# A change to a kernel

A Trainium2 kernel in raw Bass. Each change is traced through the code before it is run; then its result is given, and at the end why.

## The inputs

From the reference program:

~~~python
D_MODEL = 2048
BATCH = 1
SEQ = 256
DEPTH = 1
MIX_WIDTH = D_MODEL
DIFF_WIDTH = MIX_WIDTH // 2
MLA_WIDTH = MIX_WIDTH - DIFF_WIDTH
DH_DIFF = 64
DV_DIFF = 2 * DH_DIFF
H_DIFF = DIFF_WIDTH // DV_DIFF
QK_NOPE = 128
QK_ROPE = 64
QK_HEAD = QK_NOPE + QK_ROPE
V_MLA = 128
H_MLA = MLA_WIDTH // V_MLA
Q_LORA = 512
KV_LORA = 256
ROPE_THETA = 10000.0
D_FF = ((8 * D_MODEL + 3 * 256 - 1) // (3 * 256)) * 256
REL_BUCKETS = 32
REL_MAX_DIST = 128
Q_BLOCK = 128
EPS = 1e-6
Q_DIFF_COLS = H_DIFF * 2 * DH_DIFF
K_DIFF_COLS = H_DIFF * 2 * DH_DIFF
V_DIFF_COLS = H_DIFF * DV_DIFF
IN_COLS = Q_DIFF_COLS + K_DIFF_COLS + V_DIFF_COLS + Q_LORA + KV_LORA + QK_ROPE
N_MEM = 256
BRANCH_W = 1024
N_BRANCH = 3
CHUNK = 128
SG_GROUPS = 8
SG_GROUP_W = BRANCH_W // SG_GROUPS
SSM_GROUP_W = 16
SSM_GROUPS = BRANCH_W // SSM_GROUP_W
SSM_STATE = 64
XA_HEADS = 4
XA_HEAD_DIM = BRANCH_W // XA_HEADS
N_IN = 7 * BRANCH_W + N_BRANCH * D_MODEL
DT_MIN = 1e-3
DT_MAX = 1e-1
EIG_CLIP = 1e-4
def setup_inputs(seed=0):
    out = dict(first_inputs(seed))
    for name, value in second_inputs(seed + 1).items():
        if name != "x":
            out[name + "_2"] = value
    return out
def setup_inputs(seed=0):
    import zlib
    import numpy as np
    out = dict(_drawn_inputs(seed))
    spreads = {}
    factors = {'g_norm1': 8.0,
     'g_q_diff': 8.0,
     'g_k_diff': 8.0,
     'lambda_vecs': 8.0,
     'g_subln': 23.774,
     'g_q_a': 8.0,
     'g_kv_a': 8.0,
     'g_q_mla': 8.0,
     'g_k_mla': 8.0,
     'g_norm2': 7.068,
     'mem_norm_g_2': 41.711,
     'sg_ln_g_2': 42.456,
     'sg_ln_b_2': 64.0,
     'ssm_a_re_2': 64.0,
     'ssm_a_im_2': 26.352,
     'ssm_log_dt_2': 27.616,
     'ssm_b_re_2': 35.032,
     'ssm_b_im_2': 37.008,
     'ssm_c_re_2': 36.416,
     'ssm_c_im_2': 37.72,
     'glu_w_2': 27.0,
     'glu_b_2': 64.0,
     'pre_norm_g_2': 4.963,
     'post_norm_g_2': 8.0,
     'sg_w_2': 2.723,
     'sg_b_2': 8.0,
     'ssm_d_2': 8.0}
    for name, (base, spread) in spreads.items():
        noise = np.random.default_rng([zlib.crc32(name.encode()), seed]).standard_normal(out[name].shape)
        drawn = base * np.exp(spread * noise) if base else spread * noise
        out[name] = __import__('jax').numpy.asarray(drawn.astype(out[name].dtype))
    for name, factor in factors.items():
        out[name] = (out[name] * factor).astype(out[name].dtype)
    return out
~~~

## The kernel

This version passes the check below. Parts that the changes do not touch are left out, as marked.

~~~python
from contextlib import ExitStack, contextmanager
import numpy as np
import concourse.bass as bass
from concourse import mybir
F32 = mybir.dt.float32
F32R = mybir.dt.float32r
ALU = mybir.AluOpType
ACT = mybir.ActivationFunctionType
AXX = mybir.AxisListType.X
P = 128
SEQ = 256
TT = SEQ // P
D = 2048
KD = D // P
W = 512
EPS = 1e-6
HD = 8
# ... lines 18 to 21 left out
SLOTS = 4
# ... lines 23 to 29 left out
ROUND = 12582912.0
ROWS = {}
_at = 0
for _name, _n in (("c", 16), ("g_norm1", 16), ("g_norm2", 16), ("mem_g", 16), ("pre_g", 16),
                  ("g_q_a", 4), ("g_kv_a", 2), ("g_subln", 1), ("g_q_diff", 1), ("g_k_diff", 1),
                  ("g_q_mla", 1), ("g_k_mla", 1), ("sg_b", 8), ("ssm_d", 8)):
    ROWS[_name] = (_at, _n)
    _at += _n
NROWS = _at
WIDE_ROWS = {"c": "c", "g_norm1": "g_norm1", "g_norm2": "g_norm2", "mem_g": "mem_norm_g_2", "pre_g": "pre_norm_g_2"}
ROW_DMAS = len(ROWS) - len(WIDE_ROWS) + 2
# ... lines 41 to 56 stand in the diff
TAU = 64
PHASE_BLOCKS = SEQ // TAU
LEAD = 4
DOWN2 = 40
MEM_UNITS = 4 * (D // 2 // P)
MEM_ORDER = "bbbbbbbb" + "gggg" + "bbg" * 24 + "bbgbbg" + "bbbb" + "gg" + "bbbb"
MEM_SUMS = {9: 0, 17: 1, 25: 2}
DOWN1_END = 64 + 10 + 32 + 6 * 16 + 4 * 12
XG_END, BR0_END, BR2_END, GLU_END, F_END, OUT_END = 112, 160, 208, 216, 264, 296
TILES = (["bx0", "bx1", "bx2", "bx3", "B0", "B1", "B2", "B3", "C0", "C1", "C2", "C3", "G0", "G1", "z0", "z1", "z2", "z3",
          "read0", "q0", "q1", "s0", "w0", "s1", "q2", "o0", "w1", "s2", "q3", "o1", "w2", "s3", "o2", "w3", "o3", "read1",
# ... lines 68 to 73 left out
class Place:
    SERIES = ("raw", "ring", "fold", "unit", "block", "chunk", "ada", "head", "norm", "tanh", "high", "link")
    def __init__(self, engine, name, link):
        self.engine, self.name, self.sem = engine, name, link
        self.n = dict.fromkeys(self.SERIES, 0)
        self.i, self.per = None, {}
    def at(self, series, ahead=0):
        v = self.n[series] + ahead
        return v if self.i is None or not self.per.get(series) else self.i * self.per[series] + v
# ... lines 83 to 97 left out
    def loop(self, key, count, **per):
        if self.sem is not None:
            per["link"] = LINKS.get((self.name, key), 0)
        before = dict(self.n)
        with self.engine.Fori(0, count) as i:
# ... lines 103 to 105 left out
        for s in self.SERIES:
# ... lines 107 to 109 left out
            self.n[s] = before[s] + count * per.get(s, 0)
def build(nc, t, out):
    ctx = ExitStack()
    with ctx:
        def sb(name, shape, dt=F32, stack=ctx):
            return stack.enter_context(nc.sbuf_tensor(name, shape, dt))
# ... lines 116 to 118 left out
        raw = sb("raw", [P, SLOTS, 2, W])
# ... lines 120 to 144 left out
        rope = sb("rope", [P, 2, TT, 32])
# ... lines 146 to 157 left out
        with ExitStack() as ph:
# ... lines 159 to 167 left out
            rb_rows = sb("rb_rows", [32, HD], stack=ph)
# ... lines 169 to 173 left out
        with ExitStack() as ph:
            proj = sb("proj", [P, TT, IN1], stack=ph)
            qm = proj[:, :, 0:1536]
            kvm = proj[:, :, 1536:3584]
            kpe = proj[:, :, 3840:3904]
# ... lines 179 to 182 left out
            k_pe = sb("k_pe", [P, TT, 64], stack=ph)
            pe_gain = sb("pe_gain", [P, 2, 64], stack=ph)
            rtmp = sb("rtmp", [P, TT, HD, 32], stack=ph)
            q_pe = sb("q_pe", [P, TT, HD, 64], stack=ph)
# ... lines 187 to 190 left out
            bias_t = sb("bias_t", [P, HD, TT, SEQ], stack=ph)
# ... lines 192 to 239 left out
        def sums_of(g):
            if g == 9:
                return turned[:, :, :].rearrange("p a n -> p (a n)")
            return acc_b[:, :] if g < BY_RING and g % 2 == 0 else acc_a
        def sum_bank(g):
            return 7 if g == BY_RING else 6
        psum = ctx.enter_context(nc.psum_tensor("psum", [P, 8, W], F32))
        line_dram = nc.dram_tensor("rel_line", (HD, P, W), F32, kind="Internal").ap()
# ... lines 248 to 252 left out
        raw_used, hi_ready, units_multiplied = sem("raw_used"), sem("hi_ready"), sem("units_multiplied")
# ... lines 254 to 260 left out
        act_link, dve_link, pool_link = sem("act_link"), sem("dve_link"), sem("pool_link")
# ... lines 262 to 264 left out
        mem_scaled, x_scaled, comb_set = sem("mem_scaled"), sem("x_scaled"), sem("comb_set")
# ... lines 266 to 272 left out
        head_out, head_scaled, head_oT, head_high, head_done = (sem("head_" + n) for n in ("out", "scaled", "oT", "high", "done"))
# ... lines 274 to 296 left out
        def _(sp):
# ... lines 298 to 305 left out
            def load_mem(seg, src):
                for kind in seg:
                    if kind == "b":
                        load("b")
# ... lines 310 to 315 left out
            def load(seg, src=None):
                for kind in seg:
                    k, c = pl.n["fold"] % KD, pl.n["fold"] // KD * AW
                    if kind == "b":
                        s = pl.slot("ring", RING)
                        sp.wait_ge(ring_used, pl.at("ring", 1))
                        sp.dma_start(ring[:, s, :], views["w_ada"][:, k, c:c + AW]).then_inc(ring_landed[s], 16)
                        pl.step("ring")
                        pl.step("fold")
                        continue
                    s = pl.slot("raw", SLOTS)
                    if pl.i is None and pl.n["raw"] < MEM_UNITS + SLOTS:
                        sp.wait_ge(mem_used, pl.at("raw", 1))
                    else:
                        sp.wait_ge(raw_used, pl.at("raw", 1))
                    if kind == "a":
                        sp.dma_start(raw[:, s, :, :].rearrange("p a n -> p (a n)"),
                                     views["w_ada"][:, k, c:c + AW]).then_inc(landed[s], 16)
                        pl.step("fold")
                    else:
                        name, k, c, width = next(src)
                        sp.dma_start(raw[:, s, :, 0:width], views[name][:, k:k + 2, bass.ds(c, width)]).then_inc(landed[s], 16)
                    pl.step("raw")
            def first_weights():
                for name, c in (("xa_wk", 0), ("xa_wv", 0), ("xa_wk", W), ("xa_wv", W)):
                    for k in range(0, KD, 2):
                        yield name, k, c, W
                for b in IN_ORDER:
                    for k in range(0, KD, 2):
                        yield "w_in", k, b * W, in_width(b)
            ahead = first_weights()
            load_mem(MEM_ORDER, ahead)
            load("gggg" + N0, ahead)
# ... lines 349 to 360 stand in the diff
                load(D_SEGS[b], walk("w_out", 0, b * W, W))
            for b in range(4):
                load(S1 + S1, walk("w_gate", 0, b * W, W))
                load(S0 + S0, walk("w_up", 0, b * W, W))
            with pl.loop("ffn", 2, raw=16) as i:
                load(S0 + S0, walk("w_gate", 0, (i + 4) * W, W))
                load(S0 + S0, walk("w_up", 0, (i + 4) * W, W))
            with pl.loop("down", 2, raw=24) as i:
                load("g" * 12, walk("w_down", 0, i * 2 * W, W))
                load("g" * 12, walk("w_down", 0, i * 2 * W + W, W))
            with pl.loop("ffn2", 5, raw=16) as i:
                load(S0 + S0, walk("w_gate", 0, (i + 6) * W, W))
                load(S0 + S0, walk("w_up", 0, (i + 6) * W, W))
            with pl.loop("down2", 2, raw=20) as i:
                load("g" * 10, walk("w_down", 24, i * 2 * W, W))
                load("g" * 10, walk("w_down", 24, i * 2 * W + W, W))
            for part in (3, 1, 0, 2, 5, 4, 6):
                for b in range(2):
                    load(S0 + S0, walk("w_in_2", 0, part * BW + b * W, W))
            for b in range(4):
                load(S0 + S0, walk("w_in_2", 0, 7 * BW + b * W, W))
                load(S0, walk("w_branch", 0, b * W, W))
            with pl.loop("branch2", 4, raw=12) as i:
                load(S0 + S0, walk("w_in_2", 0, i * W + (7 * BW + 2 * D), W))
                load(S0, walk("w_branch", 16, i * W, W))
            for b in range(2):
                load(S0, walk("glu_w", 0, b * W, W))
            with pl.loop("branch1", 4, raw=12) as i:
                load(S0 + S0, walk("w_in_2", 0, i * W + (7 * BW + D), W))
                load(S0, walk("w_branch", 8, i * W, W))
            with pl.loop("w_out_2", 2, raw=16) as i:
                load(S0 + S0, walk("w_out_2", 0, i * 2 * W, W))
                load(S0 + S0, walk("w_out_2", 0, i * 2 * W + W, W))
# ... lines 394 to 399 left out
        def _(pe):
            pl = Place(pe, "pe", None)
            pe.sem_inc(units_multiplied, SLOTS)
            pe.sem_inc(raw_used, SLOTS + MEM_UNITS)
# ... lines 404 to 409 left out
            pe.sem_inc(head_done, 2)
# ... lines 411 to 431 left out
            def multiply(seg):
                for kind in seg:
                    if kind != "g":
                        pl.step("fold")
                        pl.step("ring" if kind == "b" else "raw")
                        continue
                    pl.step("raw")
                    b, u, units, width = pl.slot("block", 2), state["u"], state["units"], state["width"]
                    if u == 0:
                        pe.wait_ge(pair_taken[b], pl.at("block", 0) // 2 + 1 if pl.i is None else taken_value(b))
                    pe.wait_ge(raw_used, pl.at("raw", SLOTS))
                    s = pl.slot("unit", SLOTS)
                    for a in range(TT):
                        for kk in range(2):
                            k = state["tile"] + 2 * u + kk
                            cut = slice(a * P, (a + 1) * P)
                            for n, (x, w) in enumerate(((state["hi"], w_hi), (state["lo"], w_hi), (state["hi"], w_lo))):
                                last = pe.matmul(pair(b)[:, a, 0:width], x[:, k, cut], w[:, s, kk, 0:width],
                                                 start=(u == 0 and kk == 0 and n == 0),
                                                 stop=(u == units - 1 and kk == 1 and n == 2))
                    last.then_inc(units_multiplied, 1)
                    pl.step("unit")
                    state["u"] += 1
                    if state["u"] == units:
                        pl.step("block")
            def taken_value(b):
                return pl.i * (pl.per["block"] // 2) + (pl.n["block"] // 2 + 1)
            def sum_ada():
                g = pl.n["ada"]
                if g < BY_RING:
                    pe.wait_ge(ring_used, RING + KD * (g + 1))
                elif g in RING_AGAIN:
                    pe.wait_ge(ring_used, RING + KD * BY_RING + RING_AGAIN[g])
                else:
                    pe.wait_ge(raw_used, pl.at("raw", SLOTS))
                pe.wait_ge(ada_taken, pl.at("ada", 1))
                at = sums_of(g)
                if g // 2 in (2, 5):
                    for j in range(2):
                        last = pe.matmul(psum[:, 6 + j, :], ones[:, :], at[:, j * W:(j + 1) * W], start=True, stop=True)
                else:
                    for j in range(8):
                        last = pe.matmul(psum[:, sum_bank(g), j:j + 1], at[:, j * P:(j + 1) * P], ones[:, 0:1], start=True, stop=True)
                last.then_inc(ada_summed, 1)
                pl.step("ada")
# ... lines 477 to 487 left out
            def multiply_mem(units):
                for _ in range(units):
# ... lines 490 to 502 left out
                    if n + 1 in MEM_SUMS:
                        sum_ada()
            def turn_and_multiply(x, kinds, ready=None, between=None):
# ... lines 506 to 513 left out
                for u in range(8):
                    pe.wait_ge(chunks_taken, 2 + before + u + 1)
                    multiply(kinds[u] if isinstance(kinds, list) else kinds)
# ... lines 517 to 538 left out
            multiply(MEM_ORDER.replace("g", ""))
            sum_ada()
# ... lines 541 to 551 left out
            def turn_latent(k, n):
                pe.wait_ge(c_scaled, 1)
                for j in range(k, k + n, 2):
                    turn([proj[:, a, 3072 + (j + jj) * P:3072 + (j + jj + 1) * P] for jj in range(2) for a in range(TT)])
            for n in range(1, 8):
                begin(x_hi, x_lo, 0, 8, in_width(IN_ORDER[n]))
                seg = B7 if n < 7 else G8
                if n == 7:
                    break
                if n == 1:
                    turn_steps()
                    for k in range(0, 8, 2):
                        multiply(seg[2 * k:2 * k + 4])
                        turn([k_tok[:, a, (k + j) * P:(k + j + 1) * P] for j in range(2) for a in range(TT)])
                    continue
                multiply(seg[:8])
                if n == 4:
                    turn_latent(4, 2)
                multiply(seg[8:])
                if n == 3:
                    turn_latent(0, 4)
                if n in (2, 4, 6):
                    sum_ada()
# ... lines 575 to 593 left out
            multiply(G8[:3])
            turn_first()
            multiply(G8[:2])
            score_first()
            multiply(G8[:3])
# ... lines 599 to 605 left out
            def weigh(s, wT, value, h, bank):
                pe.wait_ge(head_wT_taken, h)
                pe.wait_ge(head_done, h)
# ... lines 609 to 633 left out
                    last.then_inc(head_scored, 1)
            def weigh_diff(i):
                for s in range(2):
                    turn_weights(s, lg[:, s, 0, :], head_mixed, pl.at("head", s + 1))
                for s in range(2):
                    weigh(s, stT[:, s, 1, :], lambda kt: proj[:, kt, i * 256 + 2048 + s * P:i * 256 + 2048 + (s + 1) * P],
                          pl.at("head", s + 1), 4 * s + 3)
            def turn_out_diff():
                for s in range(2):
                    turn_out(s, staged[:, s, 4:6, :], pl.at("head", s + 1), 4 * s + 3)
# ... lines 644 to 650 stand in the diff
            turn_diff(2)
            pe.wait_ge(pair_taken[1], pl.n["block"] // 2 + 1)
            score_diff(2)
            for i in range(HD // 2):
                weigh_diff(i)
                if i < HD // 2 - 2:
                    turn_diff(4)
                elif i == HD // 2 - 1:
                    first_latent()
                turn_out_diff()
                if i < HD // 2 - 2:
                    score_diff(4)
                pl.step("head", 2)
            pe.wait_ge(head_done, pl.at("head", 0))
            for b in range(1, 3):
                begin(c_hi, c_lo, 0, 2)
                multiply(C_Q[b])
            for b in range(4):
                begin(c_hi, c_lo, 4, 1)
                multiply("g")
            banks_free()
            def turn_mla(ahead):
                for s in range(2):
                    pe.wait_ge(head_staged, pl.at("head", ahead + s + 1))
                    for j in range(4):
                        last = pe.transpose(psum[:, 4 * s, j * P:(j + 1) * P], staged[:, s, j, :], ident[:, :])
                    if s:
# ... lines 678 to 692 left out
                        if a:
                            last.then_inc(head_scored, 1)
            def weigh_mla(i):
                for s in range(2):
                    turn_weights(s, lg[:, s, 0, :], head_exp, pl.at("head", s + 1))
                for s in range(2):
                    weigh(s, stT[:, s, 1, :], lambda kt: kvm[:, kt, i * 512 + s * 256 + P:i * 512 + (s + 1) * 256],
                          pl.at("head", s + 1), 4 * s + 1)
            def turn_out_mla():
                for s in range(2):
# ... lines 703 to 730 stand in the diff
                if b % 2:
                    sum_ada()
            def turn_hidden(n):
                pe.wait_ge(hidden_set, n)
                turn_all(hid, 4)
            def ffn_body(seg, n=None, last=False):
                begin(x_hi, x_lo, 0, 8)
                multiply(seg)
                multiply(seg)
                if n is not None:
                    turn_hidden(n)
                if last:
                    sum_ada()
                begin(x_hi, x_lo, 0, 8)
                multiply(S0 + S0)
            turn_and_multiply(xn, "ga", lambda u: pe.wait_ge(xn_set, 2 if u < 2 else 4))
            begin(x_hi, x_lo, 0, 8)
            multiply(S0 + S0)
# ... lines 749 to 753 left out
            multiply("gg")
            turn_hidden(6)
            multiply(G8)
            operand_ready()
            multiply("gg")
            for b in range(1, 4):
                begin(f_hi, f_lo, 0, 12)
                multiply("g" * 12)
# ... lines 762 to 778 left out
            def up_to(u):
                while pl.n["unit"] - first < u:
# ... lines 781 to 784 left out
                    elif at >= F_END:
                        if (at - F_END) % 8 == 0:
                            begin(m_hi, m_lo, 0, 8)
                    elif at < XG_END:
                        if at % 8 == 0:
                            begin(x_hi, x_lo, 0, 8)
                    elif BR2_END <= at < GLU_END:
                        if at % 4 == 0:
                            begin(yb_hi, yb_lo, 0, 4)
                    else:
# ... lines 795 to 797 left out
                        elif c == 8:
                            begin(yo_hi, yo_lo, 0, 4)
                    multiply("g")
# ... lines 801 to 997 left out
            for a in range(TT):
                cut = slice(a * P, (a + 1) * P)
                for i in range(SLOTS):
                    s = (pl.n["unit"] + i) % SLOTS
                    if a == 0:
                        pe.wait_ge(raw_used, pl.at("raw", SLOTS) + i + 1)
# ... lines 1004 to 1013 left out
        def _(act):
# ... lines 1015 to 1023 left out
            def split(seg, width=W):
                for kind in seg:
                    if kind == "g":
                        s, r = pl.slot("unit", SLOTS), pl.slot("raw", SLOTS)
                        act.wait_ge(landed[r], pl.landed())
                        act.wait_ge(units_multiplied, pl.at("unit", 1))
                        act.activation(w_hi[:, s, :, 0:width], raw[:, r, :, 0:width], ACT.Copy).then_inc(hi_ready, 1)
                        pl.step("unit")
                    pl.step("raw")
# ... lines 1033 to 1052 left out
            def high_and_split(hi, kinds, scale=None, shift=None):
                for k in range(0, KD, 2):
                    high(hi[:, k:k + 2, :], scale and [scale(k), scale(k + 1)], shift and [shift(k), shift(k + 1)], 4 + k // 2 % 4)
                    split(kinds)
# ... lines 1057 to 1060 left out
            def copy_out(dst, beyond, width=W):
                p = pl.slot("block", 2)
                act.wait_ge(units_multiplied, pl.at("unit", SLOTS - beyond))
                act.activation(dst, pair(p)[:, :, 0:width], ACT.Copy).then_inc(pair_taken[p], 1)
                pl.step("block")
# ... lines 1066 to 1123 left out
            for k in range(0, KD, 2):
                high(x_hi[:, k:k + 2, :], [comb[:, 0, k + j:k + j + 1] for j in range(2)], [mod_cols[:, 0, k + j:k + j + 1] for j in range(2)],
                     4 + k // 2 % 4)
                split("g" if k < 12 else "gg" if k == 12 else "")
# ... lines 1128 to 1131 left out
            def cols_of(b):
                return proj[:, :, b * W:b * W + in_width(b)]
# ... lines 1134 to 1136 left out
            def square_latent():
                for slot, lo, hi in ((3, 3072, 3584), (4, 3584, 3840)):
                    for a in range(TT):
                        last = act.activation(squares[:, a, 0:hi - lo], proj[:, a, lo:hi], ACT.Square, accum_out=stats[:, slot, a:a + 1])
# ... lines 1141 to 1143 left out
            def square_heads(a):
                act.activation(squares[:, a, :], proj[:, a, 0:D], ACT.Square).then_inc(qk_squared, 1)
# ... lines 1146 to 1150 left out
            def begin_diff(ahead):
                for s in range(2):
                    act.wait_ge(head_turned, pl.at("head", ahead + s + 1))
                    bank = 4 * s if ahead or s else 7
                    act.activation(stT[:, s, 0, 0:SEQ], psum[:, bank, 0:SEQ], ACT.Identity, scale=col("g_q_diff"))
                    act.activation(stT[:, s, 0, SEQ:2 * SEQ], psum[:, bank, SEQ:2 * SEQ], ACT.Identity,
                                   scale=col("g_k_diff")).then_inc(head_taken, 1)
# ... lines 1158 to 1167 left out
            for n in range(1, 8):
                width = in_width(IN_ORDER[n])
                split(S0, width)
                copy_out(cols_of(IN_ORDER[n - 1]), 4, in_width(IN_ORDER[n - 1]))
# ... lines 1172 to 1178 left out
                if n == 6:
                    evicted()
                    square_heads(0)
                    split("gg", width)
                    square_heads(1)
                    split("gg", width)
                    continue
                if n == 7:
                    split("gg", width)
                    begin_diff(0)
                    split("gg", width)
                    weights_diff(0)
                    continue
                split(S0, width)
                if n == 4:
                    high_latent(4)
            copy_out(cols_of(IN_ORDER[7]), 0)
# ... lines 1196 to 1198 left out
                for s in range(2):
                    take_weights(s, stT[:, s, 1, :], pl.at("head", s + 1))
                for s in range(2):
                    act.wait_ge(head_out, pl.at("head", s + 1))
                    for a in range(TT):
                        last = act.activation(staged[:, s, 4 + a, :], psum[:, 4 * s + 3, a * P:(a + 1) * P], ACT.Square,
                                              scale=P ** -0.5, accum_out=stats[:, 5 + s, a:a + 1])
                    last.then_inc(norm_asked, 1)
            def high_diff(i):
                for s in range(2):
# ... lines 1209 to 1226 stand in the diff
            act.wait_ge(head_done, pl.at("head", 2))
            def square_q(half):
                evicted()
                for a in range(TT):
                    cut = slice(half * 768, (half + 1) * 768)
                    act.activation(squares[:, a, cut], qm[:, a, cut], ACT.Square).then_inc(latent_squared, 1)
                pl.step("norm")
            def square_k(half):
                evicted()
                for a in range(TT):
# ... lines 1237 to 1254 stand in the diff
                for s in range(2):
                    act.wait_ge(head_turned, pl.at("head", ahead + s + 1))
                    act.activation(stT[:, s, 0, 0:SEQ], psum[:, 4 * s, 0:SEQ], ACT.Identity, scale=col("g_q_mla"))
                    last = act.activation(stT[:, s, 0, SEQ:2 * SEQ], psum[:, 4 * s, SEQ:2 * SEQ], ACT.Identity, scale=col("g_k_mla"))
                    if s:
                        last = act.activation(turned[:, 0, :], psum[:, 3, :], ACT.Copy)
                    last.then_inc(head_taken, 1)
            def weights_mla(ahead):
                for s in range(2):
                    act.wait_ge(head_max, pl.at("head", ahead + s + 1))
# ... lines 1265 to 1274 left out
                    act.activation(x_hi[:, i * 2 + 8 + s:i * 2 + 9 + s, :], psum[:, 4 * s + 1, 256:512].unsqueeze(1),
                                   ACT.Copy).then_inc(head_high, 1)
            begin_mla(0)
            begin_mla(2)
            weights_mla(0)
            for i in range(HD // 2 - 1):
                take_weights_mla()
                weights_mla(2)
                if i < HD // 2 - 2:
                    begin_mla(4)
# ... lines 1285 to 1291 stand in the diff
                act.wait_ge(x1_block, done)
                for a in range(TT):
                    last = act.activation(to[a], x1[:, a, b * W:(b + 1) * W], ACT.Square, accum_out=part_sums[:, a, b:b + 1])
                pl.link(last)
                act.sem_inc(x1_squared, 1)
# ... lines 1297 to 1306 stand in the diff
            all_multiplied()
            high_and_split(x_hi, "ga", lambda k: comb[:, 1, k:k + 1], lambda k: mod_cols[:, 2, k:k + 1])
            def high_hidden(at):
                for k in range(2):
                    high(f_hi[:, bass.ds(at + 2 * k, 2), :])
            def ffn_body(seg, at=None):
                split(seg + seg + S0)
                if at is not None:
                    high_hidden(at)
                    act.wait_ge(chunks_turned, pl.at("chunk", 0))
                tanh_out(hid[:, :, :], 4)
                split(S0)
            split(S0)
            tanh_out(hid[:, :, :], 4)
            split(S0)
# ... lines 1322 to 1328 left out
            split(S0 + "gg")
            high_hidden(20)
            split("g" * 42)
# ... lines 1332 to 1339 left out
            def up_to(u):
                split("g" * (first + u + LEAD - pl.n["unit"]))
# ... lines 1342 to 1546 left out
            for b in range(4):
                split("g" * max(0, first + min(F_END + 8 * b + 8 + LEAD, OUT_END) - pl.n["unit"]))
# ... lines 1549 to 1563 left out
        def _(dve):
            pl = Place(dve, "dve", dve_link)
            link = pl.link
            def work(seg, width=W):
                for kind in seg:
                    r = pl.slot("raw", SLOTS)
                    if kind == "g":
                        s = pl.slot("unit", SLOTS)
                        dve.wait_ge(hi_ready, pl.at("unit", 1))
                        dve.tensor_tensor(w_lo[:, s, :, 0:width], raw[:, r, :, 0:width], w_hi[:, s, :, 0:width].bitcast(F32),
                                          ALU.subtract).then_inc(raw_used, 1)
                        pl.step("unit")
                    else:
                        g, k = pl.n["fold"] // KD, pl.n["fold"] % KD
                        to, c = sums_of(g), c_act[:, 2, k:k + 1]
                        if kind == "b":
                            s = pl.slot("ring", RING)
                            src = ring[:, s, :]
                            dve.wait_ge(ring_landed[s], 16 * (pl.n["ring"] // RING + 1))
                            dve.wait_ge(ring_used, pl.at("ring", RING))
                            before = g - 1 if g < BY_RING or g == 9 else g
                        else:
                            src = raw[:, r, :, :].rearrange("p a n -> p (a n)")
                            dve.wait_ge(landed[r], pl.landed())
                            dve.wait_ge(raw_used, pl.at("raw", SLOTS))
                            before = g
                        if k:
                            last = dve.scalar_tensor_tensor(to, src, c, to, ALU.mult, ALU.add)
                        else:
                            if before > 0:
                                dve.wait_ge(ada_summed, before)
                            last = dve.tensor_scalar(to, src, c, None, ALU.mult)
                        pl.step("fold")
                        if kind == "b":
                            last.then_inc(ring_used, 1)
                            pl.step("ring")
                            continue
                        last.then_inc(raw_used, 1)
                    pl.step("raw")
            def take_ada(g):
                dve.wait_ge(ada_summed, g + 1)
                if g // 2 in (2, 5):
                    c = g % 2 * AW
                    row = gate_row[:, c:c + AW].rearrange("p (a n) -> p a n", a=2)
                    dve.tensor_tensor(row, psum[:, 6:8, :], row, ALU.add).then_inc(ada_taken, 1)
                else:
                    m, c = {0: 0, 1: 1, 3: 2, 4: 3}[g // 2], g % 2 * 8
                    dve.tensor_tensor(mod_cols[:, m, c:c + 8], psum[:, sum_bank(g), 0:8], b_cols[:, 8 * g:8 * g + 8], ALU.add).then_inc(ada_taken, 1)
# ... lines 1612 to 1669 left out
            take_ada(0)
# ... lines 1671 to 1674 left out
            take_ada(1)
# ... lines 1676 to 1698 left out
            take_ada(2)
# ... lines 1700 to 1702 left out
            take_ada(3)
# ... lines 1704 to 1709 left out
            def scale_latent():
                dve.wait_ge(norm_given, pl.at("norm", 2))
                for slot, lo, hi in ((3, 3072, 3584), (4, 3584, 3840)):
                    for a in range(TT):
                        last = dve.tensor_scalar(proj[:, a, lo:hi], proj[:, a, lo:hi], stats[:, slot, a:a + 1], None, ALU.mult)
                last.then_inc(c_scaled, 1)
                pl.step("norm", 2)
            def sum_heads(a):
                dve.wait_ge(qk_squared, a + 1)
                last = dve.tensor_reduce(head_stats[:, a * 32:a * 32 + 32], squares[:, a, :].rearrange("p (g n) -> p g n", n=64), AXX, ALU.add)
                if a == 1:
                    last.then_inc(norm_asked, HD // 2)
            heads_given = pl.n["norm"] + 2
            qk_scale = head_stats[:, :].rearrange("p (a g) -> p a g", a=TT)
            def stage_diff(i, s, ahead=0):
# ... lines 1725 to 1727 left out
                for n in range(2):
                    h = 2 * (i + ahead) + s
                    src = proj[:, :, 1024 * n + P * h:1024 * n + P * (h + 1)].rearrange("p a (c d) -> p a c d", c=2)
# ... lines 1731 to 1744 left out
            for n in range(1, 8):
                seg, width = B7 if n < 7 else G8, in_width(IN_ORDER[n])
                if n == 1:
                    work(seg[:4])
# ... lines 1749 to 1753 left out
                    work(seg[4:8])
                    plain([(mem_kT[:, 0:2, :].rearrange("p k t -> p (k t)"), 0, W)])
                    work(seg[8:12])
                    plain([(mem_kT[:, 2:4, :].rearrange("p k t -> p (k t)"), 0, W)])
                    work(seg[12:])
                    plain([(mem_kT[:, 4:6, :].rearrange("p k t -> p (k t)"), 0, W)])
                    continue
                if n == 7:
                    sum_heads(0)
                    work("gg")
                    sum_heads(1)
                    take_ada(6)
                    work("gg")
                    stage_diff(0, 0)
                    stage_diff(0, 1)
                    work("gg")
# ... lines 1770 to 1775 left out
                if n == 2:
                    work(seg[:4], width)
                    plain([(mem_kT[:, 6:8, :].rearrange("p k t -> p (k t)"), 0, W)])
                    work(seg[4:], width)
                    continue
                work(seg[:8], width)
# ... lines 1782 to 1785 left out
                if n in (3, 5):
                    take_ada(4 + (n - 3) // 2)
                work(seg[8:], width)
# ... lines 1789 to 1791 left out
            def take_out(s, h, from_turned, dst, src):
                dve.wait_ge(head_high, h)
                dve.tensor_tensor(dst, src.unsqueeze(1), from_turned, ALU.subtract).then_inc(head_done, 1)
# ... lines 1795 to 1810 left out
                    dve.wait_ge(norm_given, pl.at("norm", s + 1))
                    for a in range(TT):
                        last = dve.tensor_scalar(staged[:, s, 4 + a, :], psum[:, 4 * s + 3, a * P:(a + 1) * P],
                                                 stats[:, 5 + s, a:a + 1], None, ALU.mult)
                    last.then_inc(head_scaled, 1)
            def end_diff(i):
                for s in range(2):
                    h = slice(i * 2 + s, i * 2 + s + 1)
                    take_out(s, pl.at("head", s + 1), x_hi[:, h, :].bitcast(F32), x_lo[:, h, :], turned[:, s, 0:SEQ])
                pl.step("norm", 2)
# ... lines 1821 to 1842 stand in the diff
                at = (slice(None),) * (len(x.shape) - 1)
                x1, x2, d1, d2 = x[at + lo], x[at + hi], dst[at + lo], dst[at + hi]
                dve.tensor_tensor(d1, x1, cos, ALU.mult)
                dve.tensor_tensor(d2, x2, cos, ALU.mult)
                link(dve.tensor_tensor(tmp, x2, sin, ALU.mult))
                link(dve.tensor_tensor(d1, d1, tmp, ALU.subtract))
                link(dve.tensor_tensor(tmp, x1, sin, ALU.mult))
                link(dve.tensor_tensor(d2, d2, tmp, ALU.add))
            q4 = qm.rearrange("p a (h n) -> p a h n", n=192)[:, :, :, P:192]
            gain_q = pe_gain[:, 0:1, :].unsqueeze(1).to_broadcast([P, TT, HD // 2, 64])
            wide = [rope[:, n, :, :].unsqueeze(2).to_broadcast([P, TT, HD // 2, 32]) for n in range(2)]
            def stats_of(first, half):
                return head_stats[:, first:first + 16].rearrange("p (a h) -> p a h", a=TT)[:, :, 4 * half:4 * half + 4]
            def sum_q(half):
                dve.wait_ge(latent_squared, 2 * half + 2)
                for a in range(TT):
                    last = dve.tensor_reduce(stats_of(0, half)[:, a, :],
                                             squares[:, a, half * 768:(half + 1) * 768].rearrange("p (h n) -> p h n", n=192), AXX, ALU.add)
                last.then_inc(norm_asked, 1)
            def rotate_q(half):
                heads = slice(4 * half, 4 * half + 4)
                link(dve.tensor_tensor(q4[:, :, heads, :], q4[:, :, heads, :], gain_q, ALU.mult))
                rotate(q_pe[:, :, heads, :], q4[:, :, heads, :], rtmp[:, :, heads, :], wide[0], wide[1])
            def sum_k(half):
                dve.wait_ge(latent_squared, 4 + 2 * half + 2)
                for a in range(TT):
                    last = dve.tensor_reduce(stats_of(16, half)[:, a, :], lg[:, a, half, :].rearrange("p (h n) -> p h n", n=P), AXX, ALU.add)
                link(last)
                for a in range(TT):
# ... lines 1872 to 1891 stand in the diff
            k_by = head_stats[:, 16:32].rearrange("p (a h) -> p a h", a=TT)
            def finish_scores(h, s, scale):
                dve.wait_ge(head_scored, h)
                link(dve.tensor_reduce(small[:, s, 0:2], psum[:, 4 * s + 2, :].rearrange("p (a k) -> p a k", a=TT), AXX, ALU.max,
                                       negate=True))
                dve.tensor_scalar(small[:, s, 0:2], small[:, s, 0:2], scale, None, ALU.mult).then_inc(head_max, 1)
            def stage_mla(i, ahead):
                for s in range(2):
                    h = i * 2 + ahead + s
                    if s == 0 and h:
                        dve.wait_ge(head_turned, HD + h)
# ... lines 1903 to 1908 left out
                    dve.tensor_tensor(staged[:, 1, 4:6, part], k_pe[:, :, :], hk.to_broadcast([P, TT, 64]),
# ... lines 1910 to 1928 left out
                    h = slice(i * 2 + 8 + s, i * 2 + 9 + s)
                    take_out(s, pl.at("head", s + 1), x_hi[:, h, :].bitcast(F32), x_lo[:, h, :], psum[:, 4 * s + 1, 256:512])
            stage_mla(0, 0)
            stage_mla(0, 2)
            work("aa")
            max_mla(0)
            sum_q(1)
            sum_k(1)
            work("aa")
            rotate_q(1)
# ... lines 1939 to 1957 stand in the diff
            scale_mla()
            work("gg")
            end_mla(HD // 2 - 1)
            pl.step("head", 2)
            def add_gated(b, beyond, signal=True):
                p = pl.slot("block", 2)
                cut = slice(b * W, (b + 1) * W)
                dve.wait_ge(units_multiplied, pl.at("unit", SLOTS - beyond))
                gate = gate_row[:, cut].unsqueeze(1).to_broadcast([P, TT, W])
                dve.tensor_tensor(xn[:, :, cut], pair(p), gate, ALU.mult).then_inc(pair_taken[p], 1)
# ... lines 1968 to 1972 left out
            for b in range(4):
                seg = D_SEGS[b]
                work(seg[4 if b == 0 else 0:8])
                if b == 1:
                    dve.wait_ge(x1_in, 16)
                if b > 0:
                    add_gated(b - 1, seg[:8].count("g"))
                work(seg[8:])
                if b == 2:
                    take_ada(8)
            add_gated(3, 0)
            take_ada(9)
# ... lines 1985 to 1987 left out
            def sum_parts(slot, sem, count):
                dve.wait_ge(sem, count)
# ... lines 1990 to 2020 left out
            def ffn_body(seg, at=None, g=None):
                work(seg)
                if at is not None:
                    up_hidden(4)
                work(seg + S0)
# ... lines 2026 to 2028 left out
                if g is not None:
                    take_ada(g)
# ... lines 2031 to 2040 left out
            work("gg")
            low_hidden(20)
            work("gg" + S0)
# ... lines 2044 to 2163 left out
            def take_low(name, k, count, hi=yo_hi, lo=yo_lo):
                n = TILE[f"{name}{k}"]
                dve.wait_ge(tile_high, count)
# ... lines 2167 to 2476 left out
        def _(pool):
# ... lines 2478 to 2497 left out
            for k, name in enumerate(("cos", "sin")):
                pool.dma_start(rope[:, k, :, :], tok_view(t[name])).then_inc(small_in, 16)
            pool.dma_start(side[:, :], t["side"]).then_inc(side_in, 16)
            def inverse_root(slot, width, count, at=0):
                pool.wait_ge(norm_asked, pl.at("norm", 1))
                v = (head_stats if slot is None else stats[:, slot])[:, at:at + width]
                pl.link(pool.tensor_scalar(v, v, 1.0 / count, EPS, ALU.mult, ALU.add))
# ... lines 2505 to 2508 left out
            pool.tensor_copy(rb_wide[:, :].rearrange("p (h j) -> p h j", h=HD),
                             rb_rows[:, :].unsqueeze(2).to_broadcast([32, HD, P // HD])).then_inc(heads_spread, 1)
# ... lines 2511 to 2514 left out
            pool.dma_start(line_dram.rearrange("h (j r) n -> (h j) r n", r=HD),
                           rb_line[:, :].unsqueeze(1).to_broadcast([P, HD, W])).then_inc(line_out, 16)
# ... lines 2517 to 2523 left out
            for a in range(TT):
                pool.dma_start(bias_t[:, :, a, :],
                               bass.AP(line_dram.tensor, SEQ - 1 - a * P, [[W - 1, P], [P * W, HD], [1, SEQ]])).then_inc(bias_in, 16)
            by_pair = head_stats[:, :].rearrange("p (a n g) -> p a n g", a=TT, n=2)
            for pair_ in range(HD // 2):
# ... lines 2529 to 2532 left out
            with pl.loop("diff", HD // 2, norm=2) as i:
# ... lines 2534 to 2548 left out
            pool.wait_ge(head_done, 2 + 16)
# ... lines 2550 to 2640 left out
def kernel(**inputs):
# ... lines 2642 to 2646 left out
    for name, value in inputs.items():
# ... lines 2648 to 2650 left out
        elif name == "w_branch_2":
            a = a.reshape(-1, D)
        elif name != "rel_bias":
# ... lines 2654 to 2665 left out
~~~

## The check

Each version is built for the chip and then run in the instruction-level simulator with its race detector on. The run must end, and the outputs must be finite and agree with the reference within bounds. A version can fail by a data race, a semaphore race, a deadlock, NaN or inf, wrong values, a read of memory that it has not written, or a refusal by the build. The simulator fills memory that was never written with NaN and refuses most reads of bytes that still belong to an earlier tile.

## Change 1, to the kernel above

~~~diff
--- before.py
+++ after.py
@@ -41,16 +41,15 @@
 SMALL_DMAS = 8
 S0 = "gggg"
 S1 = "gagagaga"
-A8 = "aaaaaaaa"
-A4 = "aaaa"
+A2 = "aa"
 A12 = "aaaaaaaaaaaa"
-C_Q = ("gaga", "gaga", "gg")
+C_Q = ("gg", "ggaaaa", "gg")
 IN_ORDER = (6, 7, 0, 1, 2, 3, 4, 5)
 G8 = "gggggggg"
 B2 = "bbg" * 8
 B7 = "gbgbgbgbgbgbgbg"
 N0 = "gbgbgbgbgbgbgg"
-D_SEGS = ("gggggggg", "gbgbgbgbgbgbgbgb", "ggggbbgbgbbgbg", "gbgbgbgbgbgbgg")
+D_SEGS = ("ggggaa" + "gaa" * 4, "gbgbgbgbgbgbgbg", "gbgbgbgbgbgbgbg", "gbgbgbgbgbgbgg")
 RING_AGAIN = {8: 4, 9: 20}
 BY_RING = 7
 QUARTERS = 4
@@ -349,12 +348,11 @@
             for b in range(1, 6):
                 load(B7, ahead)
             load("gbgbgb" + "g" * 9, ahead)
-            load(A8)
             for b in range(3):
                 load(C_Q[b], walk("w_q_b", 0, b * W, W))
             for b in range(4):
                 load("g", walk("w_kv_b", 0, b * W, W))
-            load(A4 + A12)
+            load(A2 + A12)
             for b in range(4):
                 if b == 1:
                     sp.wait_ge(head_done, 2 + 16)
@@ -644,7 +642,6 @@
             def first_latent():
                 begin(c_hi, c_lo, 0, 2)
                 multiply(C_Q[0])
-            multiply(A8)
             pe.wait_ge(pair_taken[0], (pl.n["block"] + 1) // 2 + 1)
             pe.wait_ge(chunks_taken, pl.at("chunk", 2))
             pe.wait_ge(head_max, 2)
@@ -703,28 +700,29 @@
                     turn_out(s, scaled_mla[:, s, :, :], pl.at("head", s + 1), 4 * s + 1)
             def first_out():
                 pe.wait_ge(head_exp, pl.at("head", 2))
-                multiply(A12)
+                multiply(A12[10:])
                 begin(x_hi, x_lo, 0, 8)
                 multiply("gg")
             turn_mla(0)
             score_mla(0)
             turn_mla(2)
             score_mla(2)
-            multiply(A4)
-            sum_ada()
+            multiply(A2 + A12[:10])
             for i in range(HD // 2):
                 weigh_mla(i)
                 if i < HD // 2 - 2:
                     turn_mla(4)
+                elif i == HD // 2 - 2:
+                    sum_ada()
                 elif i == HD // 2 - 1:
                     first_out()
                 turn_out_mla()
                 if i < HD // 2 - 2:
                     score_mla(4)
                 pl.step("head", 2)
-            multiply("ggggg")
+            multiply(D_SEGS[0][2:-3])
             pe.wait_ge(head_done, pl.at("head", 0))
-            multiply("g")
+            multiply(D_SEGS[0][-3:])
             for b in range(1, 4):
                 begin(x_hi, x_lo, 0, 8)
                 multiply(D_SEGS[b])
@@ -1209,18 +1207,18 @@
                     act.wait_ge(head_oT, pl.at("head", s + 1))
                     pl.link(act.activation(turned[:, s, 0:SEQ], psum[:, 4 * s + 3, 256:512], ACT.Identity, scale=comb[:, 2, 0:1]))
                     act.activation(x_hi[:, i * 2 + s:i * 2 + s + 1, :], turned[:, s, 0:SEQ].unsqueeze(1), ACT.Copy).then_inc(head_high, 1)
-            split(A8)
             begin_diff(2)
             for i in range(HD // 2 - 1):
                 square_out()
+                if i < HD // 2 - 2:
+                    begin_diff(4)
                 weights_diff(2)
                 high_diff(i)
-                if i < HD // 2 - 2:
-                    begin_diff(4)
                 pl.step("head", 2)
                 pl.step("norm", 2)
             split(C_Q[0])
             square_out()
+            split(C_Q[1])
             high_diff(HD // 2 - 1)
             pl.step("head", 2)
             pl.step("norm", 2)
@@ -1237,18 +1235,20 @@
                     k = kvm[:, a, half * 1024:(half + 1) * 1024].rearrange("p (h n) -> p h n", n=256)[:, :, 0:P]
                     act.activation(lg[:, a, half, :].rearrange("p (h n) -> p h n", n=P), k, ACT.Square).then_inc(latent_squared, 1)
                 pl.step("norm")
-            for b in range(1, 3):
-                split(C_Q[b])
-                copy_out(proj[:, :, (b - 1) * W:b * W], 2)
+            copy_out(proj[:, :, 0:W], 2)
+            split(C_Q[2])
+            copy_out(proj[:, :, W:2 * W], 2)
+            split("g")
             square_q(0)
             split("g")
-            copy_out(proj[:, :, 2 * W:3 * W], 1)
+            copy_out(proj[:, :, 2 * W:3 * W], 2)
+            split("g")
             square_q(1)
-            for b in range(1, 4):
-                split("g")
-                copy_out(proj[:, :, (b + 2) * W:(b + 3) * W], 1)
-                if b == 2:
-                    square_k(0)
+            copy_out(proj[:, :, 3 * W:4 * W], 2)
+            split("g")
+            copy_out(proj[:, :, 4 * W:5 * W], 2)
+            square_k(0)
+            copy_out(proj[:, :, 5 * W:6 * W], 1)
             copy_out(proj[:, :, 6 * W:7 * W], 0)
             square_k(1)
             def begin_mla(ahead):
@@ -1285,7 +1285,7 @@
                 high_mla(i)
                 pl.step("head", 2)
             take_weights_mla()
-            split(A4 + A12 + S0)
+            split(A2 + A12 + S0)
             high_mla(HD // 2 - 1)
             pl.step("head", 2)
             def square_block(b, done, to):
@@ -1297,10 +1297,10 @@
             spare = [x1_spare[:, a, :] for a in range(TT)]
             for b in range(4):
                 seg = D_SEGS[b]
-                split("g" * (seg[:8].count("g") - (4 if b == 0 else 0)))
+                split(seg[4 if b == 0 else 0:8].replace("b", ""))
                 if b:
                     square_block(b - 1, b, spare)
-                split("g" * seg[8:].count("g"))
+                split(seg[8:].replace("b", ""))
             pl.step("block", 4)
             square_block(3, 4, spare)
             pl.step("norm")
@@ -1821,22 +1821,21 @@
             pl.step("norm", HD // 2)
             for s in range(2):
                 stage_diff(0, s, 1)
-            work("aa")
             mix_diff(0)
             for i in range(HD // 2 - 1):
                 if i < HD // 2 - 2:
                     for s in range(2):
                         stage_diff(i, s, 2)
-                work("a")
                 scores_diff(i, 2)
                 scale_diff()
-                work("a")
                 mix_diff(2)
                 end_diff(i)
                 pl.step("head", 2)
             work(C_Q[0])
             scale_diff()
+            work(C_Q[1][:4])
             end_diff(HD // 2 - 1)
+            work(C_Q[1][4:])
             pl.step("head", 2)
             def rotate(dst, x, tmp, cos, sin):
                 lo, hi = (slice(0, 32),), (slice(32, 64),)
@@ -1872,20 +1871,20 @@
                     k = stats_of(16, half)[:, a, :]
                     last = dve.tensor_scalar(k, k, head_stats[:, 32 + a:33 + a], None, ALU.add)
                 last.then_inc(norm_asked, 1)
-            work(C_Q[1] + C_Q[2])
+            work(C_Q[2])
             dve.wait_ge(pe_in, 32)
-            sum_q(0)
-            work("g")
-            rotate_q(0)
-            work("g")
             link(dve.tensor_tensor(k_pe[:, :, :], kpe, kpe, ALU.mult))
             link(dve.tensor_reduce(head_stats[:, 32:34], k_pe[:, :, :], AXX, ALU.add))
             link(dve.tensor_tensor(kpe, kpe, pe_gain[:, 1:2, :].to_broadcast([P, TT, 64]), ALU.mult))
+            rotate(k_pe[:, :, :], kpe, rtmp[:, :, 0, :], rope[:, 0, :, :], rope[:, 1, :, :])
             work("g")
-            rotate(k_pe[:, :, :], kpe, rtmp[:, :, 0, :], rope[:, 0, :, :], rope[:, 1, :, :])
+            sum_q(0)
+            work("gg")
+            rotate_q(0)
             work("g")
             pl.step("block", 7)
             sum_k(0)
+            work(A2)
             dve.wait_ge(norm_given, pl.at("norm", 2))
             pl.step("norm", 2)
             q_by = head_stats[:, 0:16].rearrange("p (a h) -> p a h", a=TT)
@@ -1939,19 +1938,21 @@
             sums_mla(0)
             for i in range(HD // 2 - 1):
                 if i == 2:
-                    work("aaaa")
+                    work("a")
                 max_mla(2)
                 if i == 0:
                     dve.wait_ge(norm_given, pl.at("norm", 2))
                     pl.step("norm", 2)
                     stage_mla(0, 4)
-                    take_ada(BY_RING)
-                work("a")
+                if i < 2:
+                    work("a")
                 scale_mla()
                 sums_mla(2)
                 if i == 0:
                     stage_mla(1, 4)
                 work("aa" if i else "a")
+                if i == 2:
+                    take_ada(BY_RING)
                 end_mla(i)
                 pl.step("head", 2)
             work("gg")
~~~

### Trace

1. Hunks in diff order.
- Constants: `A8`, `A4` become `A2`; `C_Q` is ("gg","ggaaaa","gg"); `D_SEGS[0]` gains ten `a`, the next two get seven `b` each. This touches raw slots, ring, `acc_a`, `raw_used`, `ring_used`.
- SP: `load(A8)` removed, `A4 + A12` becomes `A2 + A12`.
- PE: `multiply(A8)` removed; `sum_ada()` for group 7 moves into the MLA loop at i=2 (PSUM bank 7); D_SEGS[0] is sliced `[2:-3]`, `[-3:]`.
- ACT: `begin_diff(4)` goes before `weights_diff(2)`; `split(C_Q[1])` comes earlier; latent copies and squares are reordered; D_SEGS splits are sliced.
- DVE: `a` folds are redistributed; k_pe rotation precedes sum_q(0); `take_ada(BY_RING)` moves to i=2.

2. Do the fold counts still agree? Old `a`: 8+4+4+12 = 28; old `b` in D_SEGS: 8+6+6 = 20. New `a`: 4 in C_Q, 14 in A2+A12, 10 in D_SEGS[0] = 28. New `b`: 7+7+6 = 20. With BY_RING = 7 and KD = 16, group 7 is 16 `a`, group 8 is 12 `a` then 4 `b`, and group 9 is 16 `b`. `RING_AGAIN = {8: 4, 9: 20}` matches.

3. Does DVE consume A2+A12 exactly? A2 gives 2, "aa" 2, "aa" 2; i=0: 1+1; i=1: 1+2; i=2: 1+2. The sum is 14, then `work("gg")`. Group 7 has 4 from C_Q plus 12 of these, ending at the first "a" of i=2, before `max_mla(2)`.

4. Can the moved sum for group 7 deadlock? At i=2 DVE's later "aa" begins group 8, and k=0 waits `ada_summed` >= 8. PE issues that sum right after `weigh_mla(2)`, waiting for raw folds that DVE finished earlier in i=2. `scale_mla()` stands before "aa", so PE's next `turn_out_mla` does not need anything behind that wait. `take_ada(BY_RING)` follows "aa", while the sum sits in bank 7. MLA's printed banks are 4s, 4s+1, 4s+2 and 3, so bank 7 is clear of them; the bank of `turn_weights` is left out. No cycle appears.

5. PE's D_SEGS[0] = "ggggaagaagaagaagaa". `first_out` takes "gg"; `[2:-3]` is "ggaagaagaagaa", five g; `[-3:]` is "gaa", one g. That is eight units, and the last stays behind the `head_done` wait, since unit 7 reads k = 14, 15, the last MLA heads. ACT: S0 takes four, `seg[4:8]` = "aaga" one, `seg[8:]` = "agaagaagaa" three. The sum is eight, and `replace("b", "")` keeps ring kinds from stepping raw. `add_gated(b - 1, seg[:8].count("g"))` has 4 beyond, matching the four units worked.

6. ACT latent order: number C_Q units 0..5 and kv units 6..9. `copy_out(proj[:, :, 0:W], 2)` waits for units 0-1 with 2-3 beyond; the next waits for 2-3 with 4-5 beyond; the third waits for 4-5 with 6-7 beyond; then 6 with 7-8, 7 with 8-9, 8 with 9, 9 with none. Each `beyond` is right. The split of unit 8 needs unit 4 multiplied, whose pair was freed by the first copy. `square_q(0)` reads columns 0:768 after 0:1024 are copied. These close.

7. The `begin_diff(4)` move: it waits `head_turned`, which PE gives after `weigh_diff(i)`, and `square_out()` has already waited for that output, so it does not hang. It also drops the fact that `head_taken` came after `weights_diff(2)`. Whether `score_diff(4)` could now write a score bank that ACT still reads depends on the waits in `score_diff` and on the operand of `weights_diff`, both left out; not decided here.

8. Same-engine accumulation into `acc_a`: each fold with k > 0 reads and writes `to`, so it needs the previous fold complete. The `a` branch has `dve.wait_ge(raw_used, pl.at("raw", SLOTS))`; the `b` branch has only `dve.wait_ge(ring_used, pl.at("ring", RING))`, which covers previous ring folds. Where does group 8 pass from `a` to `b`? At k=11 to k=12. Index D_SEGS[0] raw units from 0: g at 0-3, 6, 9, 12, 15; a at 4, 5, 7, 8, 10, 11, 13, 14, 16, 17. Raw 17 is fold k=11. D_SEGS[1] starts with raw 18 (g), then the ring fold k=12. `sums_of(8)` is `acc_a` for both.

9. Is raw 17 complete before that ring fold by some other wait? DVE runs `work(seg[8:])` of b=0, then with b=1 directly `work(seg[0:8])`; `add_gated` comes only afterwards. Waits between are:
- `hi_ready` for the g at raw 18, unit 8 of the phase. ACT waits `units_multiplied` for unit 4, which sits at raw 6, so PE's raw_used wait there proves raw <= 6 only.
- `landed` for raw 18. SP waited raw_used >= n+1 with an initial SLOTS of 4, proving raw 14.
- `ring_landed[s]` for the b. SP issued it after the raw 18 load, so again raw 14; the `head_done` wait before it is older.
- `ring_used` up to the previous ring fold, which is far earlier.
The fold of raw 17 itself waited only for raw 16. Nothing printed shows raw 17's write complete.

10. Did the old order have this? There the last `a` was in A12, before all D_SEGS[0] units. The first `b` of D_SEGS[1] followed `hi_ready` of unit 8, which implied unit 4 multiplied, hence raw_used past every `a`. The new placement removes this cover.

11. Does one DVE g between them order the two? The Trainium skill's VectorE page says a same-engine read-after-write is not made safe by the DRAIN; it reports that a semaphore or one intervening DVE op removed the stale read on the chip. So values may well come out right, since `tensor_tensor` for unit 8 intervenes. That is an observed timing effect; no semaphore orders the pair. The kernel itself treats such pairs as needing a wait: in `sum_k`, `link(last)` stands after two reduces although another DVE op separates each reduce from its reader. A race detector built on semaphore order would report `acc_a`.

12. Remaining places. Group 9 writes `turned`, with `before = g - 1` giving `ada_summed` >= 8; its k=0 is unchanged code. The k_pe rotation is chained by `link`, and its last op in `rotate` is linked before `rotate_q(0)` reuses rtmp. `C_Q[1][:4]` = "ggaa" plus "aa" keeps raw order. `mod_cols` from group 7 is first used after the MLA phase.

13. Weighing: counts, slots and waits for progress hold. The unordered pair in steps 8-9 stands on every schedule: fold k=11 writes `acc_a` under raw_used, and fold k=12 reads and rewrites it waiting only on the ring semaphores. Step 7 is a possible second of the same kind. The forecast is a data race on `acc_a` at the start of D_SEGS[1]; the remaining doubt is whether the detector accepts in-order execution with an op between.

Verdict before the run: it fails with a data race (chance of passing: 24 in 100).

### Result

The version failed with a data race.

~~~text
PsumBankConflict: PSUM bank conflict (core 0): Activation READ(psum) and the earlier PE WRITE(psum) both use PSUM bank 3, partitions 0-31, and nothing orders them: the earlier instruction is PE instruction #1221 and engine Activation is only synchronized with PE instructions through #1207.
Prior Instruction I-3599 :  PE Matmult out=[dt.float32@psum_set+1536:[[4096, 128], [1, 512]]] in=[dt.float32r@w_lo_set+2560:[[4096, 128], [1, 512]], dt.float32r@c_hi_set+384:[[1536, 128], [1, 128]]] start_tensor_calc=False stop_tensor_calc=False tile_size=(128, 128) tile_position=(0, 0)  update:S[units_multiplied]++1
Current Instruction I-12152 : ACT Activation wait:S[head_oT]>=7 out=[dt.float32@turned_set:[[1024, 128], [1, 256]]] in=[dt.float32@psum_set+1792:[[4096, 128], [1, 256]], 0, dt.float32@comb_set+32:[[48, 128], [1, 1]], 0] func=ActivationFunctionType.Identity  update:S[act_link]++1
~~~

## Trying a fix

The ACT read is `high_diff` for i=3, s=0: offset 1792 is bank 3, columns 256:512. PE #1221 starts at 1536 in bank 3 and reads `c_hi`+384 (k=1, a=1) and `w_lo` slot 2: likely the last matmul of the first `C_Q[1]` unit, 14 instructions past #1207. PE's wait before it, `head_done` >= 8, counts the initial 2, so it proves six of eight heads. `split(C_Q[1])` formerly followed `high_diff`; moved ahead, it lets PE overwrite that bank early. A repair can order this block after all eight heads. Waiting for 10 on PE does so and keeps the early split. Separately, steps 8-9's unordered `acc_a` folds remain, so the ring branch gets the `raw_used` wait the `a` branch has.

~~~diff
--- before.py
+++ after.py
@@ -659,5 +659,5 @@
                     score_diff(4)
                 pl.step("head", 2)
-            pe.wait_ge(head_done, pl.at("head", 0))
+            pe.wait_ge(head_done, pl.at("head", 2))
             for b in range(1, 3):
                 begin(c_hi, c_lo, 0, 2)
@@ -1582,4 +1582,6 @@
                             dve.wait_ge(ring_landed[s], 16 * (pl.n["ring"] // RING + 1))
                             dve.wait_ge(ring_used, pl.at("ring", RING))
+                            if g in RING_AGAIN:
+                                dve.wait_ge(raw_used, pl.at("raw", SLOTS))
                             before = g - 1 if g < BY_RING or g == 9 else g
                         else:
~~~

The eighth `head_done` increment follows `head_high`, hence both ACT reads of banks 3 and 7. DVE reaches it after "ggaa", which needs only ACT's split and SP's loads, not these PE products, so the wait closes no cycle. The `raw_used` value equals DVE's own finished raw work plus the initial counts and orders fold k=11 before k=12. The remaining risk is a later fault among the reordered latent or MLA steps, whose helpers are partly left out. Chance of passing: 72 in 100.

The patched version passed the check.

The run confirms that PE's wait for 10 closes the bank 3 conflict; the patched version was not run on a chip. It is a cure. The early split stays; PE's `C_Q[1]` products no longer overlap the last heads' finish. The `acc_a` hunk was not tested alone, and its wait also covers group 9, more than needed. "needs only ACT's split and SP's loads" omits `dve.wait_ge(ada_summed, before)`, met by an earlier PE sum.

## Why change 1 failed

The rule is in the message and in the Trainium skill's PSUM page: different engines on one bank and quadrant must be ordered. Before the change DVE worked `C_Q[1]` after `end_diff`, whose `take_out` waits on `head_high`, so PE's `raw_used` wait came after the read. The change puts `work(C_Q[1][:4])` before `end_diff` as well as `split(C_Q[1])` before `high_diff`; the moved split alone would not have opened the race. A chip is not safe either: an overlap in time raises PSUM_COLLISION, and a product written first replaces the transposed output before ACT reads it.

The trace in hindsight. The forecast of failure was right, but by a wrong cause. Steps 8 to 10 decided it, on `acc_a`; the report is bank 3, much earlier. Step 13's "The forecast is a data race on `acc_a` at the start of D_SEGS[1]" is therefore false. Steps 6 and 12 checked unit counts and raw order for the moved `C_Q[1]`, not the PE wait worth only six heads.

Step 5 leans on a wait of the same form: after the MLA loop `pe.wait_ge(head_done, pl.at("head", 0))` asks for 16, which with the seed of 2 is fourteen heads, so it does not cover k = 14 and 15. There PE's `raw_used` wait does, because DVE works unit 7 only after `end_mla(HD // 2 - 1)`.

The recounts of steps 2, 3 and 9 hold, as do the unit counts of step 5. Whether the checker would have reported `acc_a` was not run; the patched version lacks that gap. Step 7 rested on left-out lines; the moved `begin_diff(4)` was left as it stands and passed the simulator.

To carry over. When a change moves the split or fold that feeds a matmul ahead of another engine's last access to PSUM, recompute the matmul's remaining explicit waits with their seeded values, and check that they cover that access where it shares a bank and quadrant with the matmul's output.
